# A change to a kernel

A Trainium2 kernel in Tile. Each change is traced through the code before it is run; then its result is given, and at the end why.

## The inputs

From the reference program:

~~~python
D_MODEL = 2048
BATCH = 1
SEQ = 256
DEPTH = 1
CTX_LEN = 256
GRID_W = 64
EPS = 1e-6
MLA_HEADS = 8
MLA_Q_RANK = 512
MLA_KV_RANK = 256
MLA_NOPE = 128
MLA_ROPE = 64
MLA_V = 128
MLA_SCALE = (MLA_NOPE + MLA_ROPE) ** -0.5
ROPE_BASE = 10000.0
Q_BLOCK = 128
DN_HEADS = 8
DN_DK = 128
DN_DV = 128
DN_QKV = DN_HEADS * (2 * DN_DK + DN_DV)
CONV_W = 5
CHUNK = 64
PEER_HEADS = 8
PEER_KEYS = 128
PEER_EXPERTS = PEER_KEYS * PEER_KEYS
PEER_QDIM = 256
PEER_TOPK = 16
PEER_BLOCK = 64
IN_SIZES = (MLA_Q_RANK, MLA_KV_RANK, MLA_ROPE, DN_QKV, DN_HEADS * DN_DV,
            DN_HEADS, DN_HEADS, DN_HEADS, DN_HEADS, D_MODEL, D_MODEL)
D_IN = sum(IN_SIZES)
IN_POINTS = tuple(int(p) for p in np.cumsum(IN_SIZES)[:-1])
kernel_name = 'hybrid_mla_gdn_peer_block'
_drawn_inputs = setup_inputs
def setup_inputs(seed: int = 0) -> dict:
    key = jax.random.key(seed)
    ks = jax.random.split(key, 26)
    f32 = jnp.float32
    L, D = DEPTH, D_MODEL
    def nrm(k, shape, scale=1.0):
        return jax.random.normal(k, shape, f32) * scale
    dt = jnp.exp(jax.random.uniform(ks[14], (L, 2, DN_HEADS), f32, math.log(1e-3), math.log(1e-1)))
    return {
        'x': nrm(ks[0], (BATCH, SEQ, D)),
        'c': nrm(ks[1], (BATCH, D)),
        'ctx': nrm(ks[2], (BATCH, CTX_LEN, D)),
        'c_ctx': nrm(ks[3], (D,)),
        'w_mod': nrm(ks[4], (L, D, 6 * D), 0.5 * D ** -0.5),
        'b_mod': nrm(ks[5], (L, 6 * D), 0.02),
        'norm1_w': 1.0 + nrm(ks[6], (L, D), 0.1),
        'w_in': nrm(ks[7], (L, D, D_IN), D ** -0.5),
        'mla_q_norm_w': 1.0 + nrm(ks[8], (L, MLA_Q_RANK), 0.1),
        'mla_kv_norm_w': 1.0 + nrm(ks[9], (L, MLA_KV_RANK), 0.1),
        'w_uq': nrm(ks[10], (L, MLA_Q_RANK, MLA_HEADS * (MLA_NOPE + MLA_ROPE)), MLA_Q_RANK ** -0.5),
        'w_ukv': nrm(ks[11], (L, MLA_KV_RANK, MLA_HEADS * (MLA_NOPE + MLA_V)), MLA_KV_RANK ** -0.5),
        'dn_conv_w': nrm(ks[12], (L, CONV_W, DN_QKV), CONV_W ** -0.5),
        'dn_a_log': jnp.log(jax.random.uniform(ks[13], (L, 2, DN_HEADS), f32, 1.0, 16.0)),
        'dn_dt_bias': dt + jnp.log(-jnp.expm1(-dt)),
        'dn_norm_w': 1.0 + nrm(ks[15], (L, DN_DV), 0.1),
        'w_branch_a': nrm(ks[16], (L, MLA_HEADS * MLA_V, D), (MLA_HEADS * MLA_V) ** -0.5),
        'w_branch_b': nrm(ks[17], (L, DN_HEADS * DN_DV, D), (DN_HEADS * DN_DV) ** -0.5),
        'w_out': nrm(ks[18], (L, D, D), D ** -0.5),
        'norm2_w': 1.0 + nrm(ks[19], (L, D), 0.1),
        'peer_w_q': nrm(ks[20], (L, D, PEER_HEADS * PEER_QDIM), D ** -0.5),
        'peer_sub_keys': nrm(ks[21], (L, 2, PEER_KEYS, PEER_QDIM // 2), (PEER_QDIM // 2) ** -0.5),
        'peer_u': nrm(ks[22], (L, PEER_EXPERTS, D), D ** -0.5),
        'peer_v': nrm(ks[23], (L, PEER_EXPERTS, D), PEER_HEADS ** -0.5),
        'final_norm_w': 1.0 + nrm(ks[24], (D,), 0.1),
    }
def setup_inputs(seed=0):
    import zlib
    import numpy as np
    out = dict(_drawn_inputs(seed))
    spreads = {}
    factors = {'ctx': 2.772,
     'b_mod': 3.751,
     'norm1_w': 2.863,
     'mla_q_norm_w': 8.0,
     'mla_kv_norm_w': 8.0,
     'w_uq': 3.422,
     'dn_a_log': 2.753,
     'dn_norm_w': 4.518,
     'norm2_w': 6.794,
     'peer_u': 2.672}
    for name, (base, spread) in spreads.items():
        noise = np.random.default_rng([zlib.crc32(name.encode()), seed]).standard_normal(out[name].shape)
        drawn = base * np.exp(spread * noise) if base else spread * noise
        out[name] = __import__('jax').numpy.asarray(drawn.astype(out[name].dtype))
    for name, factor in factors.items():
        out[name] = (out[name] * factor).astype(out[name].dtype)
    return out
~~~

## The kernel

This version passes the check below. Parts that the changes do not touch are left out, as marked.

~~~python
from contextlib import ExitStack
import numpy as np
import concourse.bass as bass
import concourse.tile as tile
from concourse import mybir
from concourse._compat import with_exitstack
F32 = mybir.dt.float32
F32R = mybir.dt.float32r
BF16 = mybir.dt.bfloat16
U32 = mybir.dt.uint32
AF = mybir.ActivationFunctionType
OP = mybir.AluOpType
AX = mybir.AxisListType
D = 2048
KB = 16
T = 256
TT = 512
NH = 8
EPS = 1e-6
MLA_SCALE = 192.0 ** -0.5
DK_SCALE = 128.0 ** -0.5
NEG = -1.0e30
CHUNKS = ((0, 2), (2, 6), (6, 10), (10, 14), (14, 16))
C_BMOD, C_N1, C_N2, C_QN, C_KVN, C_CONV, C_DNW, C_ALOG, C_DTB = 0, 96, 112, 128, 132, 134, 254, 255, 256
N_COL = 257
K_ID, K_IOTA, K_I16, K_PERSIST = 0, 128, 256, 272
A_PERM, A_DUPI, A_DUPP, A_COS, A_SIN, A_UF, A_UB, A_SEL = 0, 128, 256, 384, 640, 896, 1024, 1152
A_RM, N_CA = 1168, 1168 + 2 * 128
def shape_constants():
    i = np.arange(128)
    ck = np.zeros((128, K_PERSIST), np.float32)
    ck[:, K_ID:K_ID + 128] = np.eye(128)
    ck[:, K_IOTA:K_IOTA + 128] = i[None, :]
    ck[:, K_I16:K_I16 + 16] = np.arange(16)[None, :]
    ca = np.zeros((128, N_CA), np.float32)
    perm = np.zeros((128, 128), np.float32)
    for m in range(128):
        base, d = m // 32 * 32, m % 32
        if d < 16:
            perm[base + d + 16, m] = -1.0
        else:
            perm[base + d - 16, m] = 1.0
    ca[:, A_PERM:A_PERM + 128] = perm
# ... lines 44 to 51 left out
    for p in range(128):
        d = p % 64
        a = (ang_r if d < 32 else ang_c)[:, d % 16]
        ca[p, A_COS:A_COS + T] = np.cos(a)
        ca[p, A_SIN:A_SIN + T] = np.sin(a)
# ... lines 57 to 61 left out
    for d in range(2):
        low = i[None, :] < i[:, None] if d == 0 else i[None, :] > i[:, None]
        ca[:, A_RM + d * 128:A_RM + (d + 1) * 128] = np.where(low, np.float32(NEG), np.float32(0.0))
    return ck, ca
def win_order():
    r = np.arange
    tiles = {"misc": np.concatenate([r(768, 832), r(4928, 4944), np.full(16, -1), r(4944, 4960), np.full(16, -1)])}
    for h in range(8):
        tiles["q", h] = r(832 + h * 128, 832 + (h + 1) * 128)
# ... lines 71 to 75 left out
    for i in range(2):
        tiles["ckv", i] = r(512 + i * 128, 512 + (i + 1) * 128)
    for i in range(16):
        tiles["ga", i] = r(4960 + i * 128, 4960 + (i + 1) * 128)
        tiles["gb", i] = r(7008 + i * 128, 7008 + (i + 1) * 128)
    return tiles
WIN = win_order()
WIN_AT = {k: i for i, k in enumerate(WIN)}
def col_tiles(w, cols):
    k = w.shape[0] // 128
    c = np.concatenate(cols)
    g = np.take(w, np.maximum(c, 0), axis=1)
    if (c < 0).any():
        g[:, c < 0] = 0
    return np.ascontiguousarray(g.reshape(k, 128, len(cols), 128).transpose(2, 1, 0, 3))
def layout(x, c, ctx, c_ctx, w_mod, b_mod, norm1_w, w_in, mla_q_norm_w, mla_kv_norm_w, w_uq, w_ukv, dn_conv_w,
# ... lines 92 to 94 left out
    tok = np.concatenate([ctx[0], x[0]], axis=0)
    a["xT"] = np.ascontiguousarray(tok.reshape(TT, KB, 128).transpose(2, 1, 0))
    cc = np.zeros((128, KB, 32), np.float32)
    cc[:, :, 0] = c[0].reshape(KB, 128).T
    cc[:, :, 1] = c_ctx.reshape(KB, 128).T
    a["cc"] = cc
    a["crow"] = np.ascontiguousarray(c[0].reshape(1, D))
    wm = w_mod[0]
    w1 = wm[:, :2 * D].reshape(KB, 128, 2, D)
    for q, (k0, k1) in enumerate(CHUNKS):
        n = (k1 - k0) * 128
        g = 512 // n
        a["wmod1_%d" % q] = np.ascontiguousarray(
            w1[..., k0 * 128:k1 * 128].reshape(KB // g, g, 128, 2 * n).transpose(0, 2, 1, 3)).reshape(KB // g, 128, 1024)
    a["wmod2"] = np.ascontiguousarray(wm[:, 2 * D:].T.reshape(64, 128, D))
    cols = np.zeros((128, N_COL), np.float32)
# ... lines 111 to 138 left out
    a["subk"] = np.ascontiguousarray(peer_sub_keys[0].transpose(2, 0, 1))
    a["u"] = np.ascontiguousarray(peer_u[0].reshape(128, 128, KB, 128).transpose(1, 3, 2, 0)).reshape(128, 128, D)
    a["v"] = np.ascontiguousarray(peer_v[0])
    a["fnw"] = np.ascontiguousarray(final_norm_w.reshape(1, D))
# ... lines 143 to 145 left out
def tile_block(ctx: ExitStack, tc: tile.TileContext, I, out, dbg=None, upto=99):
    nc = tc.nc
    act, dve, pool, pe, sp = nc.scalar, nc.vector, nc.gpsimd, nc.tensor, nc.sync
    L, R = "left", "right"
    dbg = dbg or (lambda name, ap: None)
    def open_pool(name, bufs=1, side=None, space=None):
        st = ExitStack()
        kw = {}
        if side is not None:
            kw["side"] = side
        if space is not None:
            kw["space"] = space
        ctx.callback(st.close)
        return st.enter_context(tc.tile_pool(name=name, bufs=bufs, **kw)), st
    act.preload_act_table_set("natural_log_exp_and_others")
    kp, _ = open_pool("kp", side=L)
    st = {"extra": None}
    st["pool"], st["stack"] = open_pool("stream", side=L)
    dram, _ = open_pool("dram", space=bass.MemoryType.DRAM)
    ps_open = []
    def psum_pool(name):
        if ps_open:
            ps_open.pop()[1].close()
        ps_open.append(open_pool(name, space=bass.MemoryType.PSUM))
    def bank(tag, bufs):
        return ps_open[0][0].tile([128, 512], F32, name="ps_" + tag, tag=tag, bufs=bufs)
    def mm_ps():
        return bank("mm", 2)
    def d_ps():
        return bank("d", 3)
    def r_ps():
        return bank("r", 2)
    def o_ps():
        return bank("o", 1)
    def load_raw(src, n=1024):
        raw = st["pool"].tile([128, 1024], F32, name="raw", bufs=4)
        dst = raw[:, :n]
        if len(src.shape) == 3:
            dst = dst.rearrange("p (a b) -> p a b", a=src.shape[1])
        sp.dma_start(dst, src)
        return raw[:, :n]
    cnt = {"lo": 0}
    def split(raw):
        p, n = (st["extra"], 1) if st["extra"] is not None and cnt["lo"] % 5 == 4 else (st["pool"], 4)
        hi = p.tile([128, 512], F32R, name="hi", bufs=n)
        lo = p.tile([128, 512], F32R, name="lo", bufs=n)
        act.copy(hi, raw)
        cnt["lo"] += 1
        dve.tensor_tensor(lo, raw, hi.bitcast(F32), op=OP.subtract)
        return hi, lo
    def unit(src):
        raw = load_raw(src)
        return [split(raw[:, i:i + 512]) for i in range(0, raw.shape[-1], 512)]
    def mm3(o, lhs, rhs, start, stop, shared=False):
        lh, ll = lhs
        rh, rl = rhs
        pe.matmul(o, lh, rh, start=start, stop=False, skip_group_check=shared)
        pe.matmul(o, lh, rl, start=False, stop=False, skip_group_check=shared)
        pe.matmul(o, ll, rh, start=False, stop=stop, skip_group_check=shared)
    def blk(u, i):
        hi, lo = u[i // 4]
        i %= 4
        return hi[:, i * 128:(i + 1) * 128], lo[:, i * 128:(i + 1) * 128]
    ident = kp.tile([128, 128], F32, name="ck")
    sp.dma_start(ident, I["ck"][:, K_ID:K_ID + 128])
    cols = kp.tile([128, N_COL], F32, name="cols")
    sp.dma_start(cols, I["cols"])
    ones = kp.tile([128, 128], F32, name="ones")
    dve.memset(ones, 1.0)
    epsc = kp.tile([128, 1], F32, name="epsc")
    dve.memset(epsc, EPS)
    modc = kp.tile([128, 96], F32, name="modc")
    modx = kp.tile([128, 32], F32, name="modx")
    x1_d = dram.tile([2, 128, D], F32, name="x1_d")
    gate_d = dram.tile([32, 128, T], F32, name="gate_d")
    kr_d = dram.tile([128, TT], F32, name="kr_d")
    a_d = dram.tile([NH, 8, 128, 32], F32, name="a_d")
    q_d = dram.tile([NH, 8, 128, 32], F32, name="q_d")
    yb_d = dram.tile([128, NH, T], F32, name="yb_d")
    cq_d = dram.tile([128, 4, T], F32, name="cq_d")
    ckv_d = dram.tile([128, 2, TT], F32, name="ckv_d")
    def rstd_of(o, ss, n, tmp, newton):
        act.activation(o, ss, AF.Ln, bias=epsc, scale=1.0 / n)
        act.activation(o, o, AF.Exp, scale=-0.5)
        if newton:
            dve.tensor_scalar(tmp, ss, -0.5 / n, -0.5 * EPS, op0=OP.mult, op1=OP.add)
            dve.tensor_tensor(tmp, tmp, o, op=OP.mult)
            dve.tensor_tensor(tmp, tmp, o, op=OP.mult)
            dve.scalar_tensor_tensor(o, tmp, 1.5, o, op0=OP.add, op1=OP.mult)
    def sigmoid_of(o, x):
        act.activation(o, x, AF.Abs)
        act.activation(o, o, AF.Exp, scale=-1.0)
        act.activation(o, o, AF.Ln, bias=1.0)
        dve.scalar_tensor_tensor(o, x, 0.0, o, op0=OP.min, op1=OP.subtract)
        act.activation(o, o, AF.Exp)
    hp, st_h = open_pool("hp", side=R)
    h_hi = hp.tile([128, KB, TT], F32R, name="h_hi")
    h_lo = hp.tile([128, KB, TT], F32R, name="h_lo")
    p0, st_0 = open_pool("p0", side=L)
    cc = p0.tile([128, KB, 32], F32, name="cc")
    sp.dma_start(cc, I["cc"])
    sc_ = p0.tile([128, KB, 32], F32, name="sc_")
    sigmoid_of(sc_, cc)
    dve.tensor_tensor(sc_, sc_, cc, op=OP.mult)
    xT = p0.tile([128, KB, TT], F32, name="xT")
    psum_pool("ps1")
    selp = p0.tile([128, 2], F32, name="selp")
    for g in range(4):
        dve.tensor_copy(selp[32 * g:32 * g + 32, :], ident[32 * g:32 * g + 32, 32 * g:32 * g + 2])
    for k in range(0, KB, 4):
        sp.dma_start(xT[:, k:k + 4], I["xT"][:, k:k + 4])
    ssp = bank("mm", 2)
    for k in range(KB):
        sq = p0.tile([128, TT], F32, name="sq", bufs=2)
        act.activation(sq, xT[:, k], AF.Square)
        pe.matmul(ssp, ones, sq, start=k == 0, stop=k == KB - 1)
    rst = p0.tile([128, TT], F32, name="rst")
    tmp0 = p0.tile([128, TT], F32, name="hf", bufs=2)
    rstd_of(rst, ssp, D, tmp0, True)
    EARLY = (("misc",), (("k", 0),), (("v", 0),), (("ckv", 0),), (("ckv", 1),))
    early = {}
    wsc = p0.tile([128, 2, KB], F32, name="wsc")
    for k in range(KB):
        dve.tensor_tensor(xT[:, k], xT[:, k], rst, op=OP.mult)
    def mod_mm(q):
        n = (CHUNKS[q][1] - CHUNKS[q][0]) * 128
        g = 512 // n
        b = [bank("mm", 2) for _ in range(2 // g)]
        b = [b[i // g][:, i % g * n:i % g * n + n] for i in range(2)]
        for k in range(KB):
            if k % g == 0:
                raw = load_raw(I["wmod1_%d" % q][k // g])
            for i in range(2):
                m = (2 * k + (i ^ (k // 2 & 1))) % 4
                at = (k % g) * 2 * n + i * n
                pe.matmul(b[i][32 * m:32 * m + 32, :], sc_[:, k, :], raw[:, at:at + n],
                          start=k < 4 // g, stop=k >= KB - 4 // g, skip_group_check=True)
        return b
    def early_load(q):
        k0, k1 = CHUNKS[q]
        n = (k1 - k0) * 128
        wq_ = []
        for key in sum(EARLY, ()):
            raw = p0.tile([128, 512], F32, name="wraw", bufs=6)
            sp.dma_start(raw[:, :n], I["win"][WIN_AT[key], :, k0 * 128:k1 * 128])
            hi = p0.tile([128, 512], F32R, name="whi", bufs=7)
            lo = p0.tile([128, 512], F32R, name="wlo", bufs=7)
            act.copy(hi[:, :n], raw[:, :n])
            dve.tensor_tensor(lo[:, :n], raw[:, :n], hi[:, :n].bitcast(F32), op=OP.subtract)
            wq_.append((hi, lo))
        return wq_
    def h_part(q, b):
        k0, k1 = CHUNKS[q]
        nk = k1 - k0
        modp = o_ps()
        sb = p0.tile([128, 1024], F32, name="msb", bufs=2)
        for i in range(2):
            act.copy(sb[:, i * nk * 128:(i + 1) * nk * 128], b[i])
        for j in range(2 * nk):
            pe.matmul(modp[:, 2 * j:2 * j + 2], sb[:, j * 128:(j + 1) * 128], selp, start=True, stop=True)
        mv = modp[:, :4 * nk].rearrange("p (b r) -> p b r", r=2)
        for i in (1, 0):
            a, z = 16 * i + k0, 16 * i + k1
            dve.tensor_tensor(modc[:, a:z], mv[:, i * nk:(i + 1) * nk, 0], cols[:, C_BMOD + a:C_BMOD + z], op=OP.add)
            dve.tensor_tensor(modx[:, a:z], mv[:, i * nk:(i + 1) * nk, 1], cols[:, C_BMOD + a:C_BMOD + z], op=OP.add)
        for i, md in ((0, modx), (1, modc)):
            dve.scalar_tensor_tensor(wsc[:, i, k0:k1], md[:, 16 + k0:16 + k1], 1.0, cols[:, C_N1 + k0:C_N1 + k1],
                                     op0=OP.add, op1=OP.mult)
        for k in range(k0, k1):
            hf = p0.tile([128, TT], F32, name="hf", bufs=2)
            for i, md in ((0, modx), (1, modc)):
                sl = slice(i * T, (i + 1) * T)
                act.activation(hf[:, sl], xT[:, k, sl], AF.Identity, bias=md[:, k:k + 1], scale=wsc[:, i, k:k + 1])
            dve.tensor_copy(h_hi[:, k], hf)
            dve.tensor_tensor(h_lo[:, k], hf, h_hi[:, k].bitcast(F32), op=OP.subtract)
    def early_mm(q, wq_):
        k0, k1 = CHUNKS[q]
        it = iter(wq_)
        for keys in EARLY:
            if q == 0:
                o = (d_ps, d_ps, d_ps, r_ps, r_ps)[EARLY.index(keys)]()
                for i, key in enumerate(keys):
                    early[key] = o[:, i * T:i * T + T] if len(keys) > 1 else o
            for i, key in enumerate(keys):
                n = early[key].shape[-1]
                u = next(it)
                for kk in range(k0, k1):
                    s = slice((kk - k0) * 128, (kk - k0 + 1) * 128)
                    mm3(early[key], (u[0][:, s], u[1][:, s]), (h_hi[:, kk, TT - n:], h_lo[:, kk, TT - n:]),
                        kk == 0 and i == 0, kk == 15 and i == len(keys) - 1, len(keys) > 1)
    def silu_row(i):
        x = load_raw(I["crow"][:, i * 1024:(i + 1) * 1024].to_broadcast([128, 1024]))
        t = st["pool"].tile([128, 1024], F32, name="raw", bufs=4)
        sigmoid_of(t, x)
        dve.tensor_tensor(crow, x, t, op=OP.mult)
    b = mod_mm(0)
    for q in range(len(CHUNKS)):
        us = early_load(q)
        h_part(q, b)
        if q < len(CHUNKS) - 1:
            b = mod_mm(q + 1)
        early_mm(q, us)
# ... lines 348 to 353 left out
    macc = kp.tile([128, 64, 2], F32, name="macc")
    mod_todo = [(m, i) for i in range(2) for m in range(64)]
    def mod_unit(n=1):
        for _ in range(n):
# ... lines 358 to 360 left out
            if (m, i) == (0, 1):
                silu_row(1)
            raw = load_raw(I["wmod2"][m, :, i * 1024:(i + 1) * 1024])
            dve.scalar_tensor_tensor(raw, raw, 1.0, crow, op0=OP.mult, op1=OP.mult,
                                     accum_out=macc[:, m, i:i + 1])
            if not mod_todo:
                dve.tensor_tensor(modc[:, 32:96], macc[:, :, 0], macc[:, :, 1], op=OP.add)
                dve.tensor_tensor(modc[:, 32:96], modc[:, 32:96], cols[:, C_BMOD + 32:C_BMOD + 96], op=OP.add)
    def win_tile(key, n):
        if key in early:
            return early.pop(key)[:, :n]
        o = mm_ps()
        for i in range(2):
            u = unit(I["win"][WIN_AT[key], :, i * 1024:(i + 1) * 1024])
            mod_unit(3 if n == TT else i)
            for k in range(8):
                kk = i * 8 + k
                mm3(o[:, :n], blk(u, k), (h_hi[:, kk, TT - n:], h_lo[:, kk, TT - n:]), kk == 0, kk == 15)
        return o[:, :n]
    dn, st_dn = open_pool("dn", side=L)
    st["extra"] = dn
    crow = dn.tile([128, 1024], F32, name="crow")
    silu_row(0)
    ka = dn.tile([128, A_RM - A_UF], F32, name="ka")
    pool.dma_start(ka, I["ca"][:, A_UF:A_RM])
    masks = dn.tile([128, 2, 128], BF16, name="masks")
    o1 = win_tile(("ga", 0), T)
    o2 = win_tile(("gb", 0), T)
    raw = load_raw(I["ca"][:, A_RM:A_RM + 256], 256)
    act.copy(masks, raw.rearrange("p (a b) -> p a b", a=2))
    rc = load_raw(I["ca"][:, A_DUPI:A_UF], A_UF - A_DUPI)
    xb = dn.tile([128, 2, 4, 128], F32, name="xb")
    pool.memset(xb, 0.0)
    wz = dn.tile([128, 2, 2, 4, 128], F32, name="wz")
    pool.memset(wz, 0.0)
    identb = dn.tile([128, 128], BF16, name="identb")
    dve.tensor_copy(identb, ident)
    sel = dn.tile([128, 16], F32R, name="sel")
    dve.tensor_copy(sel, ka[:, A_SEL - A_UF:A_SEL - A_UF + 16])
    PRE = {}
    def preconv(kind, h, n):
        s = n // T
        o = win_tile((kind, h), n)
        pre = dn.tile([128, 2, T + 4], F32, name="pre", bufs=3)
        pool.memset(pre[:, :s, 0:2], 0.0)
        pool.memset(pre[:, :s, T + 2:T + 4], 0.0)
        act.copy(pre[:, :s, 2:T + 2], o.rearrange("p (s t) -> p s t", s=s))
        PRE[kind, h] = pre
    def spill(o, dst, sigmoid):
        n = o.shape[-1]
        for i in range(0, n, T):
            g = dn.tile([128, T], F32, name="gst", bufs=2)
            if sigmoid:
                sigmoid_of(g, o[:, i:i + T])
            else:
                act.copy(g, o[:, i:i + T])
            act.dma_start(dst[..., i:i + T], g)
    fills = [(k, i) for i in range(1, 16) for k in ("ga", "gb")] + [("cq", i) for i in range(4)]
    def fill(n):
        for k, i in fills[:n]:
            if k == "cq":
                spill(win_tile((k, i), T), cq_d[:, i], False)
            else:
                spill(win_tile((k, i), T), gate_d[2 * i + (k == "gb")], True)
        del fills[:n]
    F0, F1, FL = 1, 3, (2, 2, 3, 3, 4, 4, 6, 6)
    o = win_tile("misc", TT)
    mis = dn.tile([128, TT], F32, name="acc", bufs=2)
    act.copy(mis[0:64], o[0:64])
    abm = dn.tile([128, TT], F32, name="sgm", bufs=2)
    ab2 = dn.tile([128, TT], F32, name="sgm", bufs=2)
    dtb = cols[64:96, C_DTB:C_DTB + 1]
    nea = dn.tile([128, 1], F32, name="nea")
    act.activation(nea[64:96], cols[64:96, C_ALOG:C_ALOG + 1], AF.Exp)
    dve.tensor_scalar(nea[64:96], nea[64:96], -1.0, None, op0=OP.mult)
    act.activation(abm[64:96], o[64:96], AF.Abs, bias=dtb)
    act.activation(abm[64:96], abm[64:96], AF.Exp, scale=-1.0)
    act.activation(abm[64:96], abm[64:96], AF.Ln, bias=1.0)
    act.activation(ab2[64:96], o[64:96], AF.Relu, bias=dtb)
    dve.tensor_tensor(abm[64:96], abm[64:96], ab2[64:96], op=OP.add)
    dve.tensor_scalar(abm[64:96], abm[64:96], nea[64:96], None, op0=OP.mult)
    sigmoid_of(abm[96:128], o[96:128])
    cos, sin = rc[:, A_COS - A_DUPI:A_COS - A_DUPI + T], rc[:, A_SIN - A_DUPI:A_SIN - A_DUPI + T]
    pk = d_ps()
    pe.matmul(pk, rc[0:64, 0:128], mis[0:64, :], start=True, stop=True)
    pk2 = d_ps()
    pe.matmul(pk2[:, :T], rc[0:64, A_DUPP - A_DUPI:A_DUPP - A_DUPI + 128], mis[0:64, T:], start=True, stop=True)
    krs = dn.tile([128, TT], F32, name="acc", bufs=2)
    rt = dn.tile([128, T], F32, name="gst", bufs=2)
    act.copy(krs[:, :T], pk[:, :T])
    dve.tensor_tensor(rt, pk2[:, :T], sin, op=OP.mult)
    dve.tensor_tensor(krs[:, T:], pk[:, T:], cos, op=OP.mult)
    dve.tensor_tensor(krs[:, T:], krs[:, T:], rt, op=OP.add)
    act.dma_start(kr_d, krs)
    for kind in "kv":
        preconv(kind, 0, T if kind == "q" else TT)
    spill(o1, gate_d[0], True)
    spill(o2, gate_d[1], True)
    ck2 = [win_tile(("ckv", i), TT) for i in range(2)]
    sq2 = [dn.tile([128, TT], F32, name="sgm", bufs=2) for _ in range(2)]
    for i in range(2):
        act.activation(sq2[i], ck2[i], AF.Square)
    dve.tensor_tensor(sq2[0], sq2[0], sq2[1], op=OP.add)
    pn = o_ps()
    pe.matmul(pn, ones, sq2[0], start=True, stop=True)
    rsn = dn.tile([128, TT], F32, name="sgm", bufs=2)
    rstd_of(rsn, pn, 256, sq2[1], True)
    for i in range(2):
        for j in range(2):
            g = dn.tile([128, T], F32, name="gst", bufs=2)
            sl = slice(j * T, (j + 1) * T)
            dve.scalar_tensor_tensor(g, ck2[i][:, sl], cols[:, C_KVN + i:C_KVN + i + 1], rsn[:, sl],
                                     op0=OP.mult, op1=OP.mult)
            act.dma_start(ckv_d[:, i, sl], g)
    fill(F0)
    pt = d_ps()
    for c in range(4):
        pe.transpose(pt[:, c * 64:(c + 1) * 64], abm[64:128, c * 128:(c + 1) * 128], ident[64:128, 64:128])
    abT = dn.tile([128, 4, 64], F32, name="abT")
    dve.tensor_copy(abT, pt[:, :256].rearrange("p (c k) -> p c k", c=4))
    uf, ub = ka[:, 0:128], ka[:, 128:256]
    pg = d_ps()
    gcp = pg[:, 0:64].rearrange("p (d c h) -> p d c h", d=2, c=4)
    glp = pg[:, 64:128].rearrange("p (d c h) -> p d c h", d=2, c=4)
    for d in range(2):
        pe.matmul(gcp[:, d], (uf, ub)[d], abT[:, :, d * 8:d * 8 + 8], start=True, stop=True)
    for d in range(2):
        pe.matmul(glp[:, d], ones, abT[:, :, d * 8:d * 8 + 8], start=True, stop=True)
    gcs = dn.tile([128, 2, 4, 8], F32, name="gcs")
    ngc = dn.tile([128, 2, 4, 8], F32, name="ngc")
    neg = dn.tile([128, 2, 4, 8], F32, name="neg")
    egl = dn.tile([128, 2, 4, 8], F32, name="egl")
    ekd = dn.tile([128, 2, 4, 8], F32, name="ekd")
    dve.tensor_copy(gcs, gcp)
    dve.tensor_scalar(ngc, gcp, -1.0, None, op0=OP.mult)
# ... lines 496 to 500 left out
    nbt = dn.tile([128, 4, 16], F32, name="nbt")
    dve.tensor_scalar(nbt, abT[:, :, 32:48], -1.0, None, op0=OP.mult)
    nbeta = nbt.rearrange("p c (d h) -> p d c h", d=2)
    beta = abT[:, :, 32:48].rearrange("p c (d h) -> p d c h", d=2)
    pr = d_ps()
    for d in range(2):
        for c in range(4):
            pe.matmul(pr[32 * d:32 * d + 32, c * 128:(c + 1) * 128], abT[:, c, 0:32], (uf, ub)[d],
                      start=c == 0, stop=c == 3, skip_group_check=True)
    grow = dn.tile([128, TT], F32R, name="grow")
    act.copy(grow[0:64], pr[0:64])
    dve.tensor_tensor(grow[64:128], pr[0:64], grow[0:64].bitcast(F32), op=OP.subtract)
    dbg("gcs", gcs)
    dbg("abT", abT)
    dbg("grow", grow.bitcast(F32))
    def conv_silu(kind, h, n):
        s = n // T
        if (kind, h) not in PRE:
            preconv(kind, h, n)
        pre = PRE.pop((kind, h))
        acc = dn.tile([128, TT], F32, name="acc", bufs=2)
        a3 = acc[:, :n].rearrange("p (s t) -> p s t", s=s)
        j = C_CONV + ("qkv".index(kind) * 8 + h) * 5
        act.activation(a3, pre[:, :s, 0:T], AF.Copy, scale=cols[:, j:j + 1])
        for w in range(1, 5):
            dve.scalar_tensor_tensor(a3, pre[:, :s, w:w + T], cols[:, j + w:j + w + 1], a3, op0=OP.mult, op1=OP.add)
        sg = dn.tile([128, TT], F32, name="sgm", bufs=2)
# ... lines 528 to 530 left out
    def l2n(y, sg, o, n, scale):
        act.activation(sg, y, AF.Square)
        ss = d_ps()
        pe.matmul(ss[:, :n], ones, sg, start=True, stop=True)
        act.activation(sg, ss[:, :n], AF.Ln, bias=epsc)
        act.activation(sg, sg, AF.Exp, scale=-0.5)
        dve.scalar_tensor_tensor(o, y, scale, sg, op0=OP.mult, op1=OP.mult)
    H = {}
    def head_tiles(h):
        y, sg = conv_silu("k", h, TT)
        kt = dn.tile([128, TT], F32, name="kt", bufs=3)
        l2n(y, sg, kt, TT, 1.0)
        y, sg = conv_silu("v", h, TT)
        pv = d_ps()
        for c in range(4):
            pe.transpose(pv[:, c * 128:(c + 1) * 128], y[:, c * 128:(c + 1) * 128], ident)
        vt = dn.tile([128, 4, 128], F32, name="vt", bufs=3)
        act.copy(vt, pv.rearrange("p (c k) -> p c k", c=4))
        y, sg = conv_silu("q", h, T)
        qt = dn.tile([128, T], F32, name="qt", bufs=2)
# ... lines 551 to 556 left out
    ORDER = ((0, 1, 2, 3), (1, 0, 3, 2))
    def stage_a(h):
        kt, vt, qt = H[h]
        pkk = d_ps()
        for c in range(4):
            s = slice(c * 128, (c + 1) * 128)
            pe.matmul(pkk[:, s], kt[:, s], kt[:, s], start=True, stop=True)
        kk = dn.tile([128, 4, 128], F32, name="kk", bufs=1)
        act.copy(kk, pkk.rearrange("p (c k) -> p c k", c=4))
        pqk = d_ps()
        for c in range(2):
            pe.matmul(pqk[:, c * 128:(c + 1) * 128], kt[:, (c + 2) * 128:(c + 3) * 128],
                      qt[:, c * 128:(c + 1) * 128], start=True, stop=True)
        qk = dn.tile([128, T], F32, name="t1", bufs=3).rearrange("p (c k) -> p c k", c=2)
        act.copy(qk, pqk[:, :T].rearrange("p (c k) -> p c k", c=2))
        qe, at, A = {}, {}, {}
        ac = dn.tile([128, 8, 32], F32, name="ac", bufs=1)
        for d in range(2):
            pR = d_ps()
            pe.matmul(pR, sel[:, d * 8 + h:d * 8 + h + 1].to_broadcast([128, 128]), grow, start=True, stop=True)
            eg = dn.tile([128, T], F32, name="t1", bufs=3)
            act.activation(eg, pR[:, T:], AF.Exp)
            qe[d] = dn.tile([128, T], F32, name="qe", bufs=4)
            dve.tensor_tensor(qe[d], qt, eg, op=OP.mult)
            p3 = pR.rearrange("p (c k) -> p c k", c=4)
            pe.matmul(p3, identb, masks[:, d][:, None, :].to_broadcast([128, 4, 128]),
                      start=False, stop=True, skip_group_check=True)
            dd = dn.tile([128, 4, 128], F32, name="dd", bufs=1)
            for c in range(4):
                act.activation(dd[:, c], p3[:, c], AF.Exp, bias=ngc[:, d, c, h:h + 1])
            A[d] = dn.tile([128, 4, 128], F32, name="A", bufs=4)
# ... lines 588 to 591 left out
            if d == 1:
                src = d_ps().rearrange("p (c k) -> p c k", c=4)
                for c in range(4):
                    pe.transpose(src[:, c], A[d][:, c], ident)
            for b in range(4):
                p = slice(32 * b, 32 * b + 32)
                act.copy(ac[p, 4 * d:4 * d + 4], src[p, :, p])
            at[d] = dn.tile([128, 2, 128], F32, name="at", bufs=4)
# ... lines 600 to 602 left out
    XC = {}
    def solve(h):
        q = dn.tile([128, 32, 32], F32, name="qs", bufs=1)
# ... lines 606 to 608 left out
        for s in range(30, 0, -1):
            w = 31 - s
            tmp = dn.tile([128, 256], F32, name="tq", bufs=1)
# ... lines 612 to 616 left out
        xc = dn.tile([128, 8, 32], F32, name="xc", bufs=2)
        pool.dma_start(xc, q_d[h].rearrange("e p x -> p e x"))
        XC[h] = xc
    def stage_b(h):
        kt, vt, qe, at, A = H.pop(h)
        kd = {}
        pkt = d_ps()
        for c in range(4):
            pe.transpose(pkt[:, c * 128:(c + 1) * 128], kt[:, c * 128:(c + 1) * 128], ident)
        for d in range(2):
            kd[d] = dn.tile([128, 3, 128], F32, name="kd", bufs=2)
# ... lines 628 to 635 left out
        zs = dn.tile([128, T], F32, name="zs", bufs=1)
        sgz = dn.tile([128, T], F32, name="t1", bufs=3)
        sigmoid_of(sgz, o)
        dve.tensor_tensor(zs, o, sgz, op=OP.mult)
        X, XT = {}, {}
        def tr(d, x):
            p = d_ps()
            for c in range(4):
                pe.transpose(p[:, c * 128:(c + 1) * 128], x[:, c], ident)
            o = dn.tile([128, 4, 128], F32, name="XT", bufs=2)
            act.copy(o, p.rearrange("p (c k) -> p c k", c=4))
            return o
        X[0], XT[1] = xb[:, 0], xb[:, 1]
        XT[0], X[1] = tr(0, X[0]), tr(1, XT[1])
        for s in range(2):
            for d in range(2):
                pw = d_ps()
                for c in range(4):
                    pe.matmul(pw[:, c * 128:(c + 1) * 128], A[d][:, c], XT[d][:, c], start=True, stop=True)
# ... lines 655 to 657 left out
                for b in range(0, 128, 2 * n):
                    r0, c0 = (b + n, b) if d == 0 else (b, b + n)
                    act.copy(w[r0:r0 + n, :, c0:c0 + n], p4[r0:r0 + n, :, c0:c0 + n])
                px = d_ps()
                for c in range(4):
                    pe.matmul(px[:, c * 128:(c + 1) * 128], w[:, c], X[d][:, c], start=True, stop=True)
                xn = dn.tile([128, 4, 128], F32, name="X", bufs=3)
# ... lines 665 to 668 left out
        S = {}
        po = o_ps()
        first = True
        for i in range(4):
            for d in range(2):
# ... lines 674 to 677 left out
                else:
                    pks = r_ps()
                    pe.matmul(pks[:, :128], kt[:, cs], S[d], start=True, stop=True)
                    yt = dn.tile([128, 128], F32, name="y", bufs=2)
                    dve.scalar_tensor_tensor(yt, pks[:, :128], neg[:, d, c, h:h + 1], vt[:, c],
                                             op0=OP.mult, op1=OP.add)
                    y = yt
                pvn = r_ps()
                pe.matmul(pvn[:, :128], X[d][:, c], y, start=True, stop=True)
                vn = dn.tile([128, 128], F32, name="vn", bufs=3)
                dve.tensor_scalar(vn, pvn[:, :128], beta[:, d, c, h:h + 1], None, op0=OP.mult)
                if c >= 2:
                    osl = po[:, (c - 2) * 128:(c - 1) * 128]
                    qs = slice((c - 2) * 128, (c - 1) * 128)
                    pe.matmul(osl, S[d], qe[d][:, qs], start=first, stop=False, skip_group_check=True)
                    first = False
                    pe.matmul(osl, vn, at[d][:, c - 2], start=False, stop=i == 3, skip_group_check=True)
                if i < 3:
                    pS = r_ps()
                    pe.matmul(pS[:, :128], kd[d][:, i], vn, start=True, stop=True)
                    sn = dn.tile([128, 128], F32, name="S", bufs=4)
                    if i == 0:
                        dve.tensor_copy(sn, pS[:, :128])
                    else:
                        dve.scalar_tensor_tensor(sn, S[d], egl[:, d, c, h:h + 1], pS[:, :128],
                                                 op0=OP.mult, op1=OP.add)
                    S[d] = sn
        on = dn.tile([128, T], F32, name="t1", bufs=3)
# ... lines 706 to 708 left out
        sq = dn.tile([128, T], F32, name="t1", bufs=3)
        act.activation(sq, po[:, :T], AF.Square)
        pss = d_ps()
        pe.matmul(pss[:, :T], ones, sq, start=True, stop=True)
        rs = dn.tile([128, T], F32, name="t1", bufs=3)
        rstd_of(rs, pss[:, :T], 128, None, False)
        dve.scalar_tensor_tensor(on, on, cols[:, C_DNW:C_DNW + 1], rs, op0=OP.mult, op1=OP.mult)
        dve.tensor_tensor(on, on, zs, op=OP.mult)
# ... lines 717 to 739 left out
    yb_hi = b1.tile([128, NH, T], F32R, name="yb_hi")
    yb_lo = b1.tile([128, NH, T], F32R, name="yb_lo")
    ya_hi = b1.tile([128, NH, T], F32R, name="ya_hi")
    ya_lo = b1.tile([128, NH, T], F32R, name="ya_lo")
    mg = b1.tile([128, KB, T], F32, name="mg")
    xl = b1.tile([128, KB, T], F32, name="xl")
    def load_yb():
        for h in range(NH):
            y = b1.tile([128, T], F32, name="yst", bufs=2)
            sp.dma_start(y, yb_d[:, h])
            act.copy(yb_hi[:, h], y)
            dve.tensor_tensor(yb_lo[:, h], y, yb_hi[:, h].bitcast(F32), op=OP.subtract)
    def branch(i, wn, yh, yl, gi):
        u = unit(I[wn][i])
        o = mm_ps()
        for k in range(8):
            mm3(o[:, :T], blk(u, k), (yh[:, k], yl[:, k]), k == 0, k == 7)
        g = b1.tile([128, T], F32, name="g", bufs=3)
        sp.dma_start(g, gate_d[2 * i + gi])
        return o, g
    ckv_hi = b1.tile([128, 2, TT], F32R, name="ckvh")
    ckv_lo = b1.tile([128, 2, TT], F32R, name="ckvl")
# ... lines 762 to 766 left out
    ka = at_.tile([128, A_UF], F32, name="ka")
    pool.dma_start(ka, I["ca"][:, :A_UF])
    krd = at_.tile([128, TT], F32, name="krd")
    pool.dma_start(krd, kr_d)
    cos, sin = ka[:, A_COS:A_COS + T], ka[:, A_SIN:A_SIN + T]
    cq = at_.tile([128, 4 * T], F32, name="pT", bufs=1).rearrange("p (k n) -> p k n", k=4)
    pool.dma_start(cq, cq_d)
    sqs = [at_.tile([128, TT], F32, name="e", bufs=3)[:, :T] for _ in range(2)]
    act.activation(sqs[0], cq[:, 0], AF.Square)
    for k in range(1, 4):
        act.activation(sqs[1], cq[:, k], AF.Square)
        pool.tensor_tensor(sqs[0], sqs[0], sqs[1], op=OP.add)
    p = d_ps()
    pe.matmul(p[:, :T], ones, sqs[0], start=True, stop=True)
    rs = at_.tile([128, TT], F32, name="e", bufs=3)[:, :T]
    rstd_of(rs, p[:, :T], 512, sqs[1], True)
    cq_hi = at_.tile([128, 4, T], F32R, name="cqh")
    cq_lo = at_.tile([128, 4, T], F32R, name="cql")
# ... lines 785 to 789 left out
    for g in range(2):
        kn = at_.tile([128, 4, TT], F32, name="kn")
        u = unit(I["wukvk"][g])
        for h in range(4):
            o = mm_ps()
            for k in range(2):
                mm3(o, blk(u, h * 2 + k), (ckv_hi[:, k], ckv_lo[:, k]), k == 0, k == 1)
            act.copy(kn[:, h], o)
        vv = at_.tile([128, 4, 4, 128], F32, name="vv")
        u = unit(I["wukvv"][g])
        for l in range(4):
            o = mm_ps()
            ls = slice(l * 128, (l + 1) * 128)
            for k in range(2):
# ... lines 804 to 806 left out
        qn = at_.tile([128, 4, T], F32, name="qn")
        qr = at_.tile([128, 2, T], F32, name="qr")
        for i in range(3):
            u = unit(I["wuq"][g * 3 + i])
            for j in range(2):
                o = mm_ps()
                for k in range(4):
                    mm3(o[:, :T], blk(u, j * 4 + k), (cq_hi[:, k], cq_lo[:, k]), k == 0, k == 3)
                if i < 2:
                    act.copy(qn[:, i * 2 + j], o[:, :T])
                else:
                    r0 = at_.tile([128, T], F32, name="r0", bufs=1)
                    act.copy(r0, o[:, :T])
                    pr = d_ps()
                    pe.matmul(pr[:, :T], perm, r0, start=True, stop=True)
                    dve.tensor_tensor(qr[:, j], pr[:, :T], sin, op=OP.mult)
# ... lines 823 to 829 left out
        for h in range(4):
            hg = g * 4 + h
            half = slice(64 * (h % 2), 64 * (h % 2) + 64)
            pT = at_.tile([128, 4 * T], F32, name="pT", bufs=1).rearrange("p (k n) -> p k n", k=4)
            for t in range(2):
                ts = slice(t * 128, (t + 1) * 128)
                s = d_ps()
                pe.matmul(s, qn[:, h, ts], kn[:, h], start=True, stop=False)
                pe.matmul(s, qr[half, h // 2, ts], krd[half, :], start=False, stop=True)
                sm = at_.tile([128, 4], F32, name="sm", bufs=2)
                dve.tensor_reduce(sm[:, 0:1], s, axis=AX.X, op=OP.max)
                dve.tensor_scalar(sm[:, 1:2], sm[:, 0:1], -MLA_SCALE, None, op0=OP.mult)
                e = at_.tile([128, TT], F32, name="e", bufs=3)
                act.activation(e, s, AF.Exp, bias=sm[:, 1:2], scale=MLA_SCALE, accum_out=sm[:, 2:3])
                dve.reciprocal(sm[:, 3:4], sm[:, 2:3])
                dve.tensor_scalar(e, e, sm[:, 3:4], None, op0=OP.mult)
                pp = d_ps()
                for l in range(4):
                    pe.transpose(pp[:, l * 128:(l + 1) * 128], e[:, l * 128:(l + 1) * 128], ident)
                act.copy(pT[:, :, ts], pp.rearrange("p (l t) -> p l t", l=4))
            o = r_ps()
            for l in range(4):
                pe.matmul(o[:, :T], vv[:, l, h], pT[:, l], start=l == 0, stop=l == 3)
# ... lines 853 to 864 left out
    hx_hi = hxp.tile([128, KB, T], F32R, name="hx_hi")
    hx_lo = hxp.tile([128, KB, T], F32R, name="hx_lo")
    mgp, st_mg = open_pool("mgp", side=R)
    mg_hi = mgp.tile([128, KB, T], F32R, name="mg_hi")
    mg_lo = mgp.tile([128, KB, T], F32R, name="mg_lo")
    for i in range(16):
# ... lines 871 to 874 left out
        dve.tensor_tensor(mg_lo[:, i], ga, mg_hi[:, i].bitcast(F32), op=OP.subtract)
    ssp = o_ps()
    wsc = b1.tile([128, KB], F32, name="wsc")
    dve.scalar_tensor_tensor(wsc, modc[:, 64:80], 1.0, cols[:, C_N2:C_N2 + 16], op0=OP.add, op1=OP.mult)
    for i in range(16):
        o = mm_ps()
        for hf in range(2):
            u = unit(I["wout"][i, :, hf * 1024:(hf + 1) * 1024])
# ... lines 883 to 887 left out
        sq = b1.tile([128, T], F32, name="sq", bufs=3)
# ... lines 889 to 897 left out
    rs = b1.tile([128, T], F32, name="rs")
    tm = b1.tile([128, T], F32, name="tm")
    rstd_of(rs, ssp[:, :T], D, tm, True)
    for k in range(KB):
        dve.tensor_tensor(mg[:, k], mg[:, k], rs, op=OP.mult)
        act.activation(hx_hi[:, k], mg[:, k], AF.Identity, bias=modc[:, 48 + k:49 + k])
        dve.scalar_tensor_tensor(hx_lo[:, k], mg[:, k], modc[:, 48 + k:49 + k], hx_hi[:, k].bitcast(F32),
                                 op0=OP.add, op1=OP.subtract)
    for t in range(2):
        for i in range(0, 16, 4):
            p = d_ps()
            for j in range(4):
                pe.transpose(p[:, j * 128:(j + 1) * 128], xl[:, i + j, t * 128:(t + 1) * 128], ident)
            xs = b1.tile([128, 512], F32, name="xs", bufs=2)
            act.copy(xs, p)
# ... lines 913 to 919 left out
    iwt = kp.tile([128, 5, T], BF16, name="iwt")
    actp, st_act = open_pool("actp", side=L)
    JS = 72
    iot = actp.tile([128, K_PERSIST - K_IOTA], F32, name="iot")
    sp.dma_start(iot, I["ck"][:, K_IOTA:])
    iota, iota16 = iot[:, 0:128], iot[:, K_I16 - K_IOTA:]
    aa0 = actp.tile([128, JS, T], F32, name="aa0")
    aa1 = actp.tile([128, 128 - JS, T], F32, name="aa1")
    def aslot(j, n=1):
        return aa0[:, j:j + n] if j < JS else aa1[:, j - JS:j - JS + n]
    def slab(j):
        return aslot(j)[:, 0]
    subk = slab(124)
    sp.dma_start(subk.rearrange("p (a b) -> p a b", a=2), I["subk"])
    for i in range(0, 16, 2):
        o = [mm_ps(), mm_ps()]
        for hf in range(2):
            for j in range(2):
# ... lines 938 to 944 left out
    def route_bufs(t):
        big, ij = slab(116 + 2 * t), slab(117 + 2 * t)
        return big, ij, big[:, 0:128]
    def route(t, h):
        ts = slice(t * 128, (t + 1) * 128)
        big, ij, bs = route_bufs(t)
        if True:
            s0 = 84 + 8 * (h % 2)
            p = bank("g", 2)
            for hf in range(2):
                pe.matmul(p[:, hf * 128:(hf + 1) * 128], slab(100 + 2 * h + hf)[:, ts],
# ... lines 956 to 994 left out
    def route_end(t):
# ... lines 996 to 1004 left out
        dve.tensor_tensor(b3, b3, big[:, 136:144][:, :, None].to_broadcast([128, 8, 16]), op=OP.mult)
        p = bank("g", 2)
        for i, a in enumerate((ij[:, 0:128], ij[:, 128:256], bs)):
            pe.transpose(p[:, i * 128:(i + 1) * 128], a, ident)
        r1 = slab(84)[:, 0:128]
        q3 = p[:, :384].rearrange("p (a t) -> p a t", a=3)
# ... lines 1011 to 1016 left out
    def u_load(j):
        if j < 128:
            for hf in range(2):
                u_units.append(unit(I["u"][j, :, hf * 1024:(hf + 1) * 1024]))
    def u_tile(j, o):
        u_load(j + 1)
        for hf in range(2):
            u = u_units.pop(0)
            for k in range(8):
                kk = hf * 8 + k
                mm3(o, blk(u, k), (hx_hi[:, kk], hx_lo[:, kk]), kk == 0, kk == 15)
    gq, st_gq = open_pool("gq", side=L)
    def grid(g, t):
        tile_, j0 = (aa0, 0) if g == 0 else (aa1, JS)
        n = tile_.shape[1]
        p = bank("g", 2)
        pv = p[:, :4 * n].rearrange("p (t j) -> p t j", t=4)
        a = gq.tile([128, 128, 4], BF16, name="ga", bufs=2)
        b = gq.tile([128, JS, 4], BF16, name="gb", bufs=2)
        bw = gq.tile([128, 3, JS, 4], BF16, name="gbw", bufs=2)
# ... lines 1037 to 1046 left out
    iota4 = gq.tile([128, 128, 4], BF16, name="iota4")
# ... lines 1048 to 1053 left out
    for j in range(0, 128, 2):
        o = bank("y", 6)
        for i in range(2):
            u_tile(j + i, o[:, i * T:(i + 1) * T])
# ... lines 1058 to 1071 left out
    fs = gp.tile([128, 2, 8], F32, name="fs")
    def wsplit(j):
        wh = gp.tile([128, T], F32R, name="wh", bufs=4)
        wl = gp.tile([128, T], F32R, name="wl", bufs=4)
        act.copy(wh, slab(j))
        dve.tensor_tensor(wl, slab(j), wh.bitcast(F32), op=OP.subtract)
        return wh, wl
    def vmm(j, w, u, c, ts_=(0, 1)):
        for t in ts_:
            ts = slice(t * 128, (t + 1) * 128)
            if j == 0:
                y[t][c] = bank("y", 6) if c < 3 else bank("g", 2)
            mm3(y[t][c], (w[0][:, ts], w[1][:, ts]), u, j == 0, j == 127)
    def fnw_load(c):
        return load_raw(I["fnw"][:, c * 512:(c + 1) * 512].to_broadcast([128, 512]), 512)
    def out_chunk(t, c, fw):
        cs = slice(c * 512, (c + 1) * 512)
        tmp = gx.tile([128, 512], F32, name="ft", bufs=2)
        dve.tensor_tensor(tmp, y[t][c], g2r[:, cs], op=OP.mult)
        dve.tensor_tensor(x1[:, t, cs], x1[:, t, cs], tmp, op=OP.add)
        act.activation(tmp, x1[:, t, cs], AF.Square, accum_out=fs[:, t, c:c + 1])
        (pool if c < 3 else dve).tensor_tensor(x1[:, t, cs], x1[:, t, cs], fw, op=OP.mult)
    v_units = {}
    def v_load(j):
        if j < 128:
            w = wsplit(j)
            u = unit(vv_[:, j, 0:1024])
            if j % 2 == 0:
                v_units["c2"] = load_raw(vv_[:, j:j + 2, 1024:1536])
            u.append(split(v_units["c2"][:, 512 * (j % 2):512 * (j % 2) + 512]))
            v_units[j] = w, u
# ... lines 1103 to 1114 left out
    g2r = gx.tile([128, D], F32, name="g2r")
    x1 = gx.tile([128, 2, D], F32, name="x1")
# ... lines 1117 to 1162 left out
def kernel(**inputs):
    import concourse.bacc as bacc
    from concourse.bass_utils import run_bass_kernel_spmd
    arrays = layout(**{k: np.asarray(v) for k, v in inputs.items()})
    nc = bacc.Bacc("TRN2", target_bir_lowering=False, num_devices=1)
    ins = {k: nc.dram_tensor("in_" + k, a.shape, mybir.dt.from_np(a.dtype), kind="ExternalInput").ap()
           for k, a in arrays.items()}
    out = nc.dram_tensor("out", (T, D), F32, kind="ExternalOutput").ap()
    with tile.TileContext(nc) as tc:
        tile_block(tc, ins, out)
    r = run_bass_kernel_spmd(nc, [{"in_" + k: a for k, a in arrays.items()}], core_ids=[0])
    return r.results[0]["out"].reshape(1, T, D)
~~~

## The check

Each version is built for the chip and then run in the instruction-level simulator with its race detector on. The run must end, and the outputs must be finite and agree with the reference within bounds. A version can fail by a data race, a semaphore race, a deadlock, NaN or inf, wrong values, a read of memory that it has not written, or a refusal by the build. The simulator fills memory that was never written with NaN and refuses most reads of bytes that still belong to an earlier tile. Tile gives a tile its slot at its first write; tiles of one tag take their slots in the order in which the code first writes them, while other ready work may be reordered; a deadlock over slots is found when the kernel is built.

## Change 1, to the kernel above

~~~diff
--- before.py
+++ after.py
@@ -20,7 +20,7 @@
 MLA_SCALE = 192.0 ** -0.5
 DK_SCALE = 128.0 ** -0.5
 NEG = -1.0e30
-CHUNKS = ((0, 2), (2, 6), (6, 10), (10, 14), (14, 16))
+CHUNKS = tuple((k, k + 2) for k in range(0, 16, 2))
 C_BMOD, C_N1, C_N2, C_QN, C_KVN, C_CONV, C_DNW, C_ALOG, C_DTB = 0, 96, 112, 128, 132, 134, 254, 255, 256
 N_COL = 257
 K_ID, K_IOTA, K_I16, K_PERSIST = 0, 128, 256, 272
@@ -262,7 +262,7 @@
     rst = p0.tile([128, TT], F32, name="rst")
     tmp0 = p0.tile([128, TT], F32, name="hf", bufs=2)
     rstd_of(rst, ssp, D, tmp0, True)
-    EARLY = (("misc",), (("k", 0),), (("v", 0),), (("ckv", 0),), (("ckv", 1),))
+    EARLY = (("misc",), (("k", 0),), (("v", 0),), (("ckv", 0),), (("ckv", 1),), (("k", 1),))
     early = {}
     wsc = p0.tile([128, 2, KB], F32, name="wsc")
     for k in range(KB):
@@ -270,8 +270,8 @@
     def mod_mm(q):
         n = (CHUNKS[q][1] - CHUNKS[q][0]) * 128
         g = 512 // n
-        b = [bank("mm", 2) for _ in range(2 // g)]
-        b = [b[i // g][:, i % g * n:i % g * n + n] for i in range(2)]
+        o = mm_ps()
+        b = [o[:, i * n:i * n + n] for i in range(2)]
         for k in range(KB):
             if k % g == 0:
                 raw = load_raw(I["wmod1_%d" % q][k // g])
@@ -279,28 +279,27 @@
                 m = (2 * k + (i ^ (k // 2 & 1))) % 4
                 at = (k % g) * 2 * n + i * n
                 pe.matmul(b[i][32 * m:32 * m + 32, :], sc_[:, k, :], raw[:, at:at + n],
-                          start=k < 4 // g, stop=k >= KB - 4 // g, skip_group_check=True)
-        return b
+                          start=k < 2, stop=k >= KB - 2, skip_group_check=True)
+        return o
     def early_load(q):
         k0, k1 = CHUNKS[q]
         n = (k1 - k0) * 128
         wq_ = []
         for key in sum(EARLY, ()):
-            raw = p0.tile([128, 512], F32, name="wraw", bufs=6)
+            raw = p0.tile([128, 256], F32, name="wraw", bufs=12)
             sp.dma_start(raw[:, :n], I["win"][WIN_AT[key], :, k0 * 128:k1 * 128])
-            hi = p0.tile([128, 512], F32R, name="whi", bufs=7)
-            lo = p0.tile([128, 512], F32R, name="wlo", bufs=7)
+            hi = p0.tile([128, 256], F32R, name="whi", bufs=12)
+            lo = p0.tile([128, 256], F32R, name="wlo", bufs=12)
             act.copy(hi[:, :n], raw[:, :n])
             dve.tensor_tensor(lo[:, :n], raw[:, :n], hi[:, :n].bitcast(F32), op=OP.subtract)
             wq_.append((hi, lo))
         return wq_
-    def h_part(q, b):
+    def h_part(q, o):
         k0, k1 = CHUNKS[q]
         nk = k1 - k0
-        modp = o_ps()
-        sb = p0.tile([128, 1024], F32, name="msb", bufs=2)
-        for i in range(2):
-            act.copy(sb[:, i * nk * 128:(i + 1) * nk * 128], b[i])
+        sb = p0.tile([128, 512], F32, name="msb", bufs=2)
+        act.copy(sb, o)
+        modp = o
         for j in range(2 * nk):
             pe.matmul(modp[:, 2 * j:2 * j + 2], sb[:, j * 128:(j + 1) * 128], selp, start=True, stop=True)
         mv = modp[:, :4 * nk].rearrange("p (b r) -> p b r", r=2)
@@ -323,7 +322,7 @@
         it = iter(wq_)
         for keys in EARLY:
             if q == 0:
-                o = (d_ps, d_ps, d_ps, r_ps, r_ps)[EARLY.index(keys)]()
+                o = (d_ps, d_ps, d_ps, r_ps, r_ps, o_ps)[EARLY.index(keys)]()
                 for i, key in enumerate(keys):
                     early[key] = o[:, i * T:i * T + T] if len(keys) > 1 else o
             for i, key in enumerate(keys):
@@ -440,6 +439,11 @@
     dve.tensor_tensor(abm[64:96], abm[64:96], ab2[64:96], op=OP.add)
     dve.tensor_scalar(abm[64:96], abm[64:96], nea[64:96], None, op0=OP.mult)
     sigmoid_of(abm[96:128], o[96:128])
+    pt = d_ps()
+    for c in range(4):
+        pe.transpose(pt[:, c * 64:(c + 1) * 64], abm[64:128, c * 128:(c + 1) * 128], ident[64:128, 64:128])
+    abT = dn.tile([128, 4, 64], F32, name="abT")
+    dve.tensor_copy(abT, pt[:, :256].rearrange("p (c k) -> p c k", c=4))
     cos, sin = rc[:, A_COS - A_DUPI:A_COS - A_DUPI + T], rc[:, A_SIN - A_DUPI:A_SIN - A_DUPI + T]
     pk = d_ps()
     pe.matmul(pk, rc[0:64, 0:128], mis[0:64, :], start=True, stop=True)
@@ -452,8 +456,8 @@
     dve.tensor_tensor(krs[:, T:], pk[:, T:], cos, op=OP.mult)
     dve.tensor_tensor(krs[:, T:], krs[:, T:], rt, op=OP.add)
     act.dma_start(kr_d, krs)
-    for kind in "kv":
-        preconv(kind, 0, T if kind == "q" else TT)
+    for kind, h in (("k", 0), ("v", 0), ("k", 1)):
+        preconv(kind, h, TT)
     spill(o1, gate_d[0], True)
     spill(o2, gate_d[1], True)
     ck2 = [win_tile(("ckv", i), TT) for i in range(2)]
@@ -461,7 +465,7 @@
     for i in range(2):
         act.activation(sq2[i], ck2[i], AF.Square)
     dve.tensor_tensor(sq2[0], sq2[0], sq2[1], op=OP.add)
-    pn = o_ps()
+    pn = d_ps()
     pe.matmul(pn, ones, sq2[0], start=True, stop=True)
     rsn = dn.tile([128, TT], F32, name="sgm", bufs=2)
     rstd_of(rsn, pn, 256, sq2[1], True)
@@ -473,11 +477,6 @@
                                      op0=OP.mult, op1=OP.mult)
             act.dma_start(ckv_d[:, i, sl], g)
     fill(F0)
-    pt = d_ps()
-    for c in range(4):
-        pe.transpose(pt[:, c * 64:(c + 1) * 64], abm[64:128, c * 128:(c + 1) * 128], ident[64:128, 64:128])
-    abT = dn.tile([128, 4, 64], F32, name="abT")
-    dve.tensor_copy(abT, pt[:, :256].rearrange("p (c k) -> p c k", c=4))
     uf, ub = ka[:, 0:128], ka[:, 128:256]
     pg = d_ps()
     gcp = pg[:, 0:64].rearrange("p (d c h) -> p d c h", d=2, c=4)
~~~

### Trace

1. The diff, in order.
- `CHUNKS`: five spans of 2 or 4 blocks become eight spans of 2. This reaches `layout` (`wmod1_q`), `mod_mm`, `early_load`, `h_part` and `early_mm`.
- `EARLY`: gains `("k", 1)`, six keys in all.
- `mod_mm`: one `mm` bank `o`, halves `o[:, 0:n]` and `o[:, n:2n]`; start at k<2, stop at k>=14; returns `o`.
- `early_load`: `wraw`, `whi`, `wlo` become 256 wide, 12 slots each.
- `h_part`: `msb` becomes 512 wide, with one copy of the bank; `modp = o` reuses the `mm` bank, not tag `o`.
- `early_mm`: the sixth key takes `o_ps`.
- `pt`/`abT` move up behind `sigmoid_of(abm[96:128], ...)`.
- `preconv` is also called for ("k", 1); `pn` moves from `o_ps` to `d_ps`.

2. Host layout. For every q, n=256 and g=2. `w1[..., k0*128:k1*128]` is (16,128,2,256), reshaped to (8,2,128,512), transposed to (8,128,2,512), flattened to (8,128,1024). The kernel reads `raw` at `(k % g)*512 + i*256`. For k=1, i=1 that is 768:1024, the last quarter. k=15 uses index 7, also the last quarter for i=1. Data and offsets agree, and the loop creates names wmod1_0 to wmod1_7.

3. Accumulation in the shared bank. Does each quadrant get exactly one start?
- k=0: i=0 gives m=0, i=1 gives m=1. k=1: m=2 and m=3. All four have start=True, one per quadrant.
- k=2: `k // 2 & 1` is 1, so i=0 gives m=1 and i=1 gives m=0, start=False. Quadrant 0, columns 256:512 had its bits cleared by k=0's start over the whole bank in that quadrant, as the Trainium skill's PSUM page describes, so this write overwrites. k=3 does the same in quadrants 3 and 2.
- k=4: m=0 for i=0, accumulating onto k=0's columns.
- k=14 and k=15 carry stop, one per quadrant (1, 0, 3, 2).
Every quadrant and column half is written four times, and no second start clears a live sum. The old expression `k < 4 // g` also gives 2 when g=2. Closed.

4. `h_part` and the reused bank. `act.copy(sb, o)` reads all 512 written columns. Half i lies at i*256, which is `i * nk * 128`, so `sb[:, j*128:...]` for j=0..3 picks the same blocks as before. Can the write to `modp` overtake the copy? Each matmul reads `sb`, which that copy writes, and the tile's WAR edge is tracked as well. The matmuls write columns 0:8 over 128 partitions with start=True; each is a complete product, so clearing bits costs nothing. `mv = modp[:, :8]` reads only those columns. `selp` adds rows 32g and 32g+1; the other rows are zero because `cc` is zero there and `sc_` is multiplied by `cc`.
Could the group check object to a new group in this bank? The old q=0 bank left the same state for later ordinary starts. The group check's exact bookkeeping is not printed, so a little doubt remains.

5. Slots of tag `mm`. First writes are in order `ssp`, bank 0, bank 1, and so on. `ssp` is released by `rstd_of`. Bank q is released by the `mv` reads of `h_part(q)`; `mod_mm(q+1)` is written after them in code and uses the other slot. `mod_mm(2)` needs bank 0, whose readers do not depend on it. No cycle. After the last chunk `o1` and `o2` take both slots until their spills. Between them only early keys are fetched, and `win_tile` returns those before it reaches `mm_ps`, ("k", 1) included.

6. Slots of tags `d`, `r`, `o`. Three d banks hold misc, k0, v0; two r banks hold ckv; the o bank holds k1. With two mm banks that is eight. Nothing else asks for `o` now until `po` in `stage_b`, since `modp` and `pn` moved; k1's bank is released by its `preconv` copy.
Does the early `pt` jam tag d? misc is last read by `sigmoid_of(abm[96:128], o[96:128])`; every value `pt` needs comes from those readers. `pt` takes misc's slot and is released by the `abT` copy. `pk` takes that one. `pk2` needs another: `pk` is read by the copy into `krs[:, :T]` and the cosine product, neither needing `pk2`, and the k0/v0 copies are independent too. `pn` comes after these. No cycle.

7. Chunk trips in `early_mm`. q=0 covers kk 0,1 with start at kk==0; q=3 covers 6,7; q=7 covers 14,15 with stop at kk==15. `s` spans 0:128 and 128:256, inside the 256-wide tiles. `early_load` writes `hi[:, :256]` entirely. Six tiles per trip against 12 slots leave room for the next trip. The tuple order gives index 5 to `o_ps`. `early[("k", 1)]` is 512 wide, as `preconv(kind, h, TT)` asks.

8. Space. The three weight tags fall from 20*2048=40960 to 36*1024=36864 bytes; `msb` falls from 8192 to 4096. The pool shrinks.

9. Moved `abT`. `abm[64:96]` and `abm[96:128]` are both finished above the new position, and `ident` is loaded early. `ka` is not read by it. Tag `sgm` has two slots, and `abm` is now released before `sq2` needs one, which loosens the old arrangement. All readers of `abT` remain below.

10. Tag `pre`, 3 slots: k0, v0, k1. `head_tiles(0)` pops k0, then v0, then asks for q0's `pre`, which can take k0's slot once its taps have run. At head 1 `conv_silu` finds ("k", 1) in `PRE`. The outer loop is left out (717 to 739), so a preconv of q0 ahead of head 0 cannot be excluded; the printed order shows none.

11. Does skipping ("k", 1) in `win_tile` starve `mod_unit`? Remaining TT tiles: k2..k7 and v1..v7, 13 tiles of 6 units, 78. T tiles: 32 ga/gb, 8 q, 4 cq make 44, plus presumably 8 z tiles (the call is in left-out lines): 52 units. Total 130 against 128 in `mod_todo`; formerly 136. The last fold into `modc[:, 32:96]` is still reached. Fills agree: 1+3+30=34, the list's length. The margin of 2 rests on z being fetched that way; its left-out source matches `sigmoid_of(sgz, o)`.

12. Weighing. No printed line gives a fault. The riskiest new access is writing `modp` over the accumulated bank, closed by `act.copy(sb, o)` feeding every one of those matmuls. Next is the modulation count, closed at 130 over 128. The forecast is a pass, with residual risk in the left-out outer loop and the group check.

Verdict before the run: it passes the check (chance of passing: 86 in 100).

### Result

The version passed the check.

## Why change 1 passed

A near version deadlocked:

~~~text
DeadlockException: Deadlock detected!
Tile sgm_1567 (needed by I-1569, InstActivation from kernel.py::461) is waiting for a slot of tag 'sgm' (without tag= or offset=, a tile's tag is its name) of pool 'dn' (bufs=2); all of that tag's slots are held by sgm_1513, sgm_1566.
Tile pre_2209 (needed by I-2210, InstMemset from kernel.py::404) is waiting for a slot of tag 'pre' (without tag= or offset=, a tile's tag is its name) of pool 'dn' (bufs=3); all of that tag's slots are held by pre_1540, pre_1821, pre_2113.
[cut]
~~~

From that version to this one:

~~~diff
--- before.py
+++ after.py
@@ -440,4 +440,9 @@
     dve.tensor_scalar(abm[64:96], abm[64:96], nea[64:96], None, op0=OP.mult)
     sigmoid_of(abm[96:128], o[96:128])
+    pt = d_ps()
+    for c in range(4):
+        pe.transpose(pt[:, c * 64:(c + 1) * 64], abm[64:128, c * 128:(c + 1) * 128], ident[64:128, 64:128])
+    abT = dn.tile([128, 4, 64], F32, name="abT")
+    dve.tensor_copy(abT, pt[:, :256].rearrange("p (c k) -> p c k", c=4))
     cos, sin = rc[:, A_COS - A_DUPI:A_COS - A_DUPI + T], rc[:, A_SIN - A_DUPI:A_SIN - A_DUPI + T]
     pk = d_ps()
@@ -452,5 +457,5 @@
     dve.tensor_tensor(krs[:, T:], krs[:, T:], rt, op=OP.add)
     act.dma_start(kr_d, krs)
-    for kind, h in (("k", 1), ("k", 0), ("v", 0)):
+    for kind, h in (("k", 0), ("v", 0), ("k", 1)):
         preconv(kind, h, TT)
     spill(o1, gate_d[0], True)
@@ -473,9 +478,4 @@
             act.dma_start(ckv_d[:, i, sl], g)
     fill(F0)
-    pt = d_ps()
-    for c in range(4):
-        pe.transpose(pt[:, c * 64:(c + 1) * 64], abm[64:128, c * 128:(c + 1) * 128], ident[64:128, 64:128])
-    abT = dn.tile([128, 4, 64], F32, name="abT")
-    dve.tensor_copy(abT, pt[:, :256].rearrange("p (c k) -> p c k", c=4))
     uf, ub = ka[:, 0:128], ka[:, 128:256]
     pg = d_ps()
~~~

The weakest place is `pn = d_ps()`, which moves this product into tag `d`. `abm` holds one of two `sgm` slots until the `pt` transposes read it. `sq2[0]` takes the slot that `ab2` leaves, and `sq2[1]` needs `abm`'s. `pn` needs both squares, through the add into `sq2[0]`.

In the near version `pt = d_ps()` stood after `fill(F0)`, so after `pn` in tag `d`. The rule, stated under the check, is that tiles of one tag are first written in code order. The ring closes: `sq2[1]` waits for `abm`, `abm` for `pt`, `pt` for the turn of `pn`, and `pn` for `sq2[1]`. The message names `sgm_1567`, needed by an activation, with `sgm_1513` and `sgm_1566` holding the slots. By the diffs' line numbers, line 461 of the near version is `act.activation(sq2[i], ck2[i], AF.Square)`, so `sgm_1567` is `sq2[1]`; the holders are then `abm` and `sq2[0]`. The `pre_2209` wait is likely downstream.

Here `pt` and its transposes follow `sigmoid_of(abm[96:128], o[96:128])` directly, ahead of `pn`. `abm` is therefore released without any square. The repair also reorders the three `preconv` calls, but these take neither an `sgm` slot nor a new `d` slot, so the ring does not depend on their order. In the kernel before change 1, `pn = o_ps()` lay in another tag, so a later `pt` did not have to wait for it.

On a chip. No chip run of this version is shown, and a pass in the simulator leaves that open.

The trace in hindsight. Steps 6 and 9 decide the case: step 6 shows `pt` served from misc's slot with "`pn` comes after these", and step 9 has `abm` "released before `sq2` needs one". Neither joins the two tags, so the move reads as something that "loosens" the order, although with `pn` in tag `d` it is necessary; step 12 ranks other risks above it. The recounts hold: 40960 to 36864 bytes, 130 units against 128, 34 fills. Steps 10, 11 and 12 rest partly on left-out lines, for the outer loop and z. The pass settles the group-check doubt of step 4 for the simulator, and the outer-loop doubt.

To carry over. When a change moves a PSUM tile to another tag, list the tiles now written after it in that tag, and check that none of them performs the read that frees an SBUF slot its own inputs need.
